# A change to a kernel

A Trainium2 kernel in Tile. Each change is traced through the code before it is run; then its result is given, and at the end why.

## The inputs

From the reference program:

~~~python
D_MODEL = 1024
BATCH = 1
SEQ = 256
DEPTH = 1
N_ATTN_HEADS = 8
HEAD_DIM = 64
D_ATTN = N_ATTN_HEADS * HEAD_DIM
MOBA_BLOCK = 256
MOBA_TOPK = 3
Q_CHUNK = 16
N_BUCKETS = 32
MAX_EXACT = N_BUCKETS // 2
MAX_DISTANCE = 128
D_LRU = D_MODEL // 2
N_LRU_BLOCKS = 8
LRU_BLOCK = D_LRU // N_LRU_BLOCKS
LRU_CONV_W = 4
LRU_C = 8.0
D_MIX = D_ATTN + D_LRU
D_IN_PROJ = 3 * D_ATTN + 2 * D_LRU
D_FF = 2816
FFN_CONV_W = 3
RMS_EPS = 1e-6
DEPTH_2 = 2
GRID_W = 64
NA_HEADS = 16
NA_HEAD_DIM = D_MODEL // NA_HEADS
NA_WIN_H = 8
NA_WIN_W = 16
MLA_HEADS = 16
MLA_Q_LORA = D_MODEL // 4
MLA_KV_LORA = D_MODEL // 8
MLA_NOPE = 64
MLA_ROPE = 32
MLA_V = 64
ROPE_THETA = 10000.0
Q_BLOCK = 128
FFN_DIM = 2816
N_EXPERTS = 8
TOP_K = 2
EXPERT_DIM = 1792
NORM_EPS = 1e-6
_drawn_inputs = setup_inputs
def setup_inputs(seed=0):
    out = dict(first_inputs(seed))
    for name, value in second_inputs(seed + 1).items():
        if name != "x":
            out[name + "_2"] = value
    return out
def setup_inputs(seed=0):
    import zlib
    import numpy as np
    out = dict(_drawn_inputs(seed))
    spreads = {}
    factors = {'b_r': 8.0,
     'b_i': 8.0,
     'b_conv_ffn': 3.061,
     'b_ada_2': 3.505,
     'na_rpb_2': 8.0,
     'mla_q_norm_2': 8.0,
     'mla_w_uq_2': 3.033,
     'mla_kv_norm_2': 8.0,
     'final_norm_2': 5.568}
    for name, (base, spread) in spreads.items():
        noise = np.random.default_rng([zlib.crc32(name.encode()), seed]).standard_normal(out[name].shape)
        drawn = base * np.exp(spread * noise) if base else spread * noise
        out[name] = __import__('jax').numpy.asarray(drawn.astype(out[name].dtype))
    for name, factor in factors.items():
        out[name] = (out[name] * factor).astype(out[name].dtype)
    return out
~~~

## The kernel

This version passes the check below. Parts that the changes do not touch are left out, as marked.

~~~python
import math
from contextlib import ExitStack, contextmanager
import numpy as np
import concourse.bass as bass
import concourse.tile as tile
from concourse import mybir
from concourse._compat import with_exitstack
F32 = mybir.dt.float32
F32R = mybir.dt.float32r
I32 = mybir.dt.int32
U32 = mybir.dt.uint32
AF = mybir.ActivationFunctionType
OP = mybir.AluOpType
AX = mybir.AxisListType
PSUM = bass.MemoryType.PSUM
DRAM = bass.MemoryType.DRAM
S, D = 256, 1024
KD = D // 128
# ... lines 19 to 23 left out
class Stream:
# ... lines 25 to 34 left out
        self.first = 0
        self.fences, self.fenced = (), 0
    def behind(self, *fences):
        self.fences, self.fenced = fences, 12
# ... lines 39 to 41 left out
        self.chunks.append(dict(tag=self.tag, dmas=dmas, tile=None, left=0))
        return len(self.chunks) - 1
    def add(self, items):
# ... lines 45 to 110 left out
    def next(self, hold=0):
        while True:
            self.ahead(hold)
            if self.pos >= self.done:
                self.prep()
            it = self.items[self.pos]
            self.pos += 1
            if it[0] == "f":
                it[2](it[3])
            self.popped += it[4]
            if it[0] == "w":
                return it[3]
    def flush(self):
        while self.pos < len(self.items) and self.items[self.pos][0] != "w":
            if self.pos >= self.done:
                self.prep()
            it = self.items[self.pos]
            self.pos += 1
            if it[0] == "f":
                it[2](it[3])
            self.popped += it[4]
# ... lines 132 to 141 left out
def consts():
    oh = np.zeros((32, 384), np.float32)
    oh[t5_index(), np.arange(384)] = 1.0
# ... lines 145 to 148 left out
    row, col = (t // 64).astype(np.float32), (t % 64).astype(np.float32)
# ... lines 150 to 153 left out
def model(ctx: ExitStack, tc: tile.TileContext, A, out, cap=128):
    nc = tc.nc
    V, SC, PE, GP, SP = nc.vector, nc.scalar, nc.tensor, nc.gpsimd, nc.sync
# ... lines 157 to 160 left out
    sh = pool("sh", 2)
    wk = pool("wk", 2)
    sm = pool("sm", 4)
    r1 = pool("r1", 4)
# ... lines 165 to 174 left out
    def pc():
        return psC.tile([128, 512], F32, name="pc")
# ... lines 177 to 189 left out
    W = Stream(tc, hp, lp, 6, r1, 4)
# ... lines 191 to 216 left out
    def plan_ada(layer, i):
# ... lines 218 to 223 left out
                ada_acc[0] = (late_pool[-1] if is_late else accp).tile([128, D], F32, name="acc")
# ... lines 225 to 244 left out
        def store_rows(ps):
# ... lines 246 to 249 left out
            row = sm.tile([KD, 128], F32, name="row")
            V.tensor_scalar(row, ps, float(plus1), None, OP.add)
            SP.dma_start(dr_ada[layer * 6 + index].rearrange("(k n) -> k n", k=KD), row)
        def finish(acc):
# ... lines 254 to 275 left out
            row = sm.tile([KD, 128], F32, name="row")
# ... lines 277 to 292 left out
        st.tag = "moe"
# ... lines 294 to 312 left out
    def phase(tag, make, adas=()):
        W.tag = tag
        ws = make()
# ... lines 316 to 349 left out
    xres = cst.tile([128, 2, D], F32, name="xres")
# ... lines 351 to 359 left out
    SC.activation(sm.tile([128, 1], F32, name="warm"), epsc, AF.Sqrt)
    g_pre_mix = bcast(A["g_pre_mix"])
    W.load()
    jp = cst.tile([128, 128], I32, name="jp")
    GP.iota(jp, pattern=[[1, 128]], base=0, channel_multiplier=-1)
    ident = cst.tile([128, 128], F32, name="ident")
    V.tensor_scalar(ident, jp, 0.0, None, op0=OP.is_equal)
    ones = cst.tile([128, 128], F32R, name="ones")
    V.tensor_scalar(ones, ident, 0.0, 1.0, op0=OP.mult, op1=OP.add)
# ... lines 369 to 412 left out
    def tokmm(acc, xT, k, w, first, last, ts=(0, 1), halves=2, n=512, o=0):
        for t in ts:
            xh, xl = (x[:, k, t * 128:(t + 1) * 128] for x in xT)
            ws = [[y[:, o + j * n:o + (j + 1) * n] for y in w] for j in range(halves)]
# ... lines 417 to 421 left out
    def warm(f=AF.Sqrt):
        d = sm.tile([128, 1], F32, name="warm")
        tc.keep_in_program_order(SC.activation(d, epsc, f))
    def rsqrt(ss, n, more=None):
        steps = rsqrt_steps(ss, n, more)
        for _ in range(2):
            next(steps)
        return next(steps)
    def rsqrt_steps(ss, n, more=None):
        y = sm.tile([128, 1], F32, name="ry")
        q = sm.tile([128, 1], F32, name="rq")
        u = sm.tile([128, 1], F32, name="ru")
        e = epsc
        if more is not None:
            e = sm.tile([128, 1], F32, name="re")
            V.tensor_scalar(e, more, 1.0 / n, EPS, OP.mult, OP.add)
            V.tensor_scalar(u, e, -0.5, None, OP.mult)
        yield
        SC.activation(y, ss, AF.Sqrt, scale=1.0 / n, bias=e)
        yield
        if more is not None:
            V.scalar_tensor_tensor(q, ss, -0.5 / n, u, op0=OP.mult, op1=OP.add)
        else:
            V.tensor_scalar(q, ss, -0.5 / n, -0.5 * EPS, OP.mult, OP.add)
        V.reciprocal(y, y)
        V.scalar_tensor_tensor(u, y, q, y, op0=OP.mult, op1=OP.mult)
        V.scalar_tensor_tensor(y, u, 1.5, y, op0=OP.add, op1=OP.mult)
        yield y
    def sumsq(junk, src):
        ss = sm.tile([128, 1], F32, name="ss")
        SC.activation(junk, src, AF.Square, accum_out=ss)
# ... lines 453 to 461 left out
    ssx = {}
    def square(t, j, again=False):
        if "junk" not in ssx:
            ssx["junk"] = cst.tile([128, 512], F32, name="junk")
        if j == 0 and not again:
            ssx[t] = sm.tile([128, 2], F32, name="ssx")
        SC.activation(ssx["junk"], xres[:, t, j * 512:(j + 1) * 512], AF.Square, accum_out=ssx[t][:, j:j + 1])
    def norm_r(t):
        return rsqrt(ssx[t][:, 1:2], D, ssx[t][:, 0:1])
    def norm_rows(t, scale, shift=None, r=None):
        r = norm_r(t) if r is None else r
        h = wk.tile([128, D], F32, name="h")
        for j in range(2):
            sl = slice(j * 512, (j + 1) * 512)
            V.scalar_tensor_tensor(h[:, sl], xres[:, t, sl], r, scale[:, sl], op0=OP.mult, op1=OP.mult)
            if shift is not None:
                (GP if (t, j) in ((0, 0), (0, 1)) else V).tensor_add(h[:, sl], h[:, sl], shift[:, sl])
        return h
    def keep_clock(n):
        if n:
            ps = pbc()
            for _ in range(n):
                tc.keep_in_program_order(PE.matmul(ps, lhsT=ones, rhs=ones[:, None, :].to_broadcast([128, 4, 128]),
                                                   start=True, stop=True))
    def norm_T(hT, scale, shift=None):
        for t in range(2):
            h = norm_rows(t, scale)
            for b in range(2):
# ... lines 490 to 502 left out
                fs = SC.copy(hi, ps)
                fv = V.tensor_sub(lo, ps, hi.bitcast(F32))
                if t == 0 and b == 0:
                    W.behind(fs, fv)
    def crossing(products, acc, g, scale, post):
        half = [slice(j * 512, (j + 1) * 512) for j in range(2)]
        tmp, h, ra, rx, ss = {}, {}, {}, {}, {}
        def times_g(t, j):
            if t not in tmp:
                tmp[t] = wk.tile([128, D], F32, name="h")
# ... lines 513 to 531 left out
        with in_order(PE, SC, V):
# ... lines 533 to 535 left out
            def sum_late():
                if late:
                    bank = pa()
                for i, (sum_rows, store_rows, row) in enumerate(late):
                    ps = bank[0:KD, i * 128:(i + 1) * 128]
                    sum_rows(row, ps)
                    stores.append(lambda f=store_rows, ps=ps: f(ps))
                late.clear()
            if post:
# ... lines 545 to 550 left out
                next(r), next(r)
                ra[0] = next(r)
# ... lines 553 to 555 left out
                square(0, 0)
                times_g(1, 1)
                square(0, 1)
                times_g(1, 0)
                rx0, r1 = x_r(0), None
                next(rx0), next(rx0)
                square_acc(1, 1)
                r1 = acc_r(1)
                next(r1), next(r1)
                rx[0] = next(rx0)
                rows_of(0, 0)
            else:
                for j in range(2):
                    times_g(0, j)
                    add_x(0, j)
                    square(0, j)
                sum_late()
                rx0 = x_r(0)
                next(rx0), next(rx0)
                times_g(1, 0)
                add_x(1, 0)
                square(1, 0)
                rx[0] = next(rx0)
                rows_of(0, 0)
            hT, shift, between, fill = yield
            banks = {}
            def shifts(t):
                for b in range(2):
                    banks[t, b] = ps = pbc().rearrange("p (j n) -> p j n", j=4)
                    if shift is not None:
                        for i, x in enumerate(shift):
                            PE.matmul(ps, lhsT=x, rhs=identr[:, b * 4:b * 4 + 4, None].to_broadcast([KD, 4, 128]),
                                      start=i == 0, stop=False)
            def turn(t, b):
                ps = banks[t, b]
                for j in range(4):
                    k = b * 4 + j
                    if shift is None:
                        PE.transpose(ps[:, j], h[t][:, k * 128:(k + 1) * 128], ident)
                    else:
                        PE.matmul(ps[:, j], lhsT=h[t][:, k * 128:(k + 1) * 128], rhs=ident, start=False, stop=j == 3,
                                  is_transpose=True)
            to = lambda t, b: [x[:, b * 4:b * 4 + 4, t * 128:(t + 1) * 128] for x in hT]
            head = lambda t, b: SC.copy(to(t, b)[0], banks[t, b])
            rest = lambda t, b: V.tensor_sub(to(t, b)[1], banks[t, b], to(t, b)[0].bitcast(F32))
            shifts(0)
            turn(0, 0)
            head(0, 0)
            if post:
                rows_of(0, 1)
                turn(0, 1)
                head(0, 1)
                ra[1] = next(r1)
                for j in range(2):
                    add_x(1, j)
                    square(1, j)
                rest(0, 0)
                rx1 = x_r(1)
                next(rx1), next(rx1)
                rest(0, 1)
            else:
                times_g(1, 1)
                add_x(1, 1)
                square(1, 1)
                rows_of(0, 1)
                turn(0, 1)
                rest(0, 0)
                rx1 = x_r(1)
                next(rx1), next(rx1)
                head(0, 1)
            for store in stores:
                store()
            shifts(1)
            if between:
                between()
            keep_clock(fill)
            rx[1] = next(rx1)
            rows_of(1, 0)
            rows_of(1, 1)
            for b in range(2):
                turn(1, b)
                fs = head(1, b)
            if not post:
                rest(0, 1)
            for b in range(2):
# ... lines 641 to 663 stand in the diff
                ws.append((k, w))
# ... lines 665 to 676 stand in the diff
        sums = sm.tile([128, 2], F32, name="sums")[:, :n]
        for i in range(n):
            if biases is not None:
                V.tensor_tensor_reduce(Ps[i], srcs[i], biases[i], scale=1.0, scalar=-3.0e38, op0=OP.add, op1=OP.max,
                                       accum_out=mx[:, i:i + 1])
            else:
                V.tensor_reduce(mx[:, i:i + 1], srcs[i], axis=AX.X, op=OP.max)
        V.tensor_scalar(mx, mx, -scale, None, OP.mult)
        for i in range(n):
            SC.activation(Ps[i], srcs[i] if biases is None else Ps[i], AF.Exp, bias=mx[:, i:i + 1], scale=scale,
                          accum_out=sums[:, i:i + 1])
        V.reciprocal(sums, sums)
        for i in range(n):
            V.tensor_scalar(Ps[i], Ps[i], sums[:, i:i + 1], None, OP.mult)
    def back(x, n):
        return x.rearrange("p (m n) -> p m n", n=n)[:, :, ::-1]
    def turn_P(P, pt, causal, rev):
        for h in range(2):
            ps = pbc()
            p3 = ps.rearrange("p (k t n) -> p k t n", k=2, t=2)
            for kt in range(2):
                for t in range(2):
                    if not (causal and kt > t):
                        PE.transpose(p3[:, kt, t], P[:, t, h, kt * 128:(kt + 1) * 128], ident)
# ... lines 701 to 704 left out
            else:
                SC.copy(*run(pt[:, h].rearrange("p k n -> p (k n)"), ps))
    def pv(pt, v, col, oT, i, causal):
        ps = pbc()
# ... lines 709 to 713 left out
        split_to(oT[0][:, i], oT[1][:, i], ps[:, :256])
    def attention(n, prepare, scores, softmax, v, oT, p, causal=False, rev=0, between={}, lead=1):
        Ps = {}
        qk = {i: prepare(i) for i in range(lead)}
        for i in range(n + 1):
            if i < n:
                sc = scores(i, qk.pop(i))
# ... lines 721 to 726 left out
            if i >= 1:
                pt = p.tile([128, 2, 2, 256], F32, name="pt")
                turn_P(Ps[i - 1], pt, causal, rev)
                pv(pt, v, (i - 1) * 128, oT, i - 1, causal)
    def scores3(ps, qh, ql, kh, kl):
        PE.matmul(ps, lhsT=qh, rhs=kh, start=True, stop=False)
        PE.matmul(ps, lhsT=qh, rhs=kl, start=False, stop=False)
        PE.matmul(ps, lhsT=ql, rhs=kh, start=False, stop=True)
    def qk_proj(p, hT, kpads, rev, qs=None):
        def f(i):
            ps = pbc()
            proj(ps[:, :256], hT)
            q = pair(p, [128, 256], "q") if qs is None else qs[i % len(qs)]
            if rev:
                split_to(*(x.rearrange("p (m n) -> p m n", n=rev) for x in q), back(ps[:, :256], rev), scale=0.125)
            else:
                split_to(*q, ps[:, :256], scale=0.125)
            ps = pbc()
            proj(ps[:, :256], hT)
            kp = kpads[i % len(kpads)]
            for h in range(2):
                sl = slice(h * 64, h * 64 + 64)
                split_to(kp[0][sl, h], kp[1][sl, h], ps[sl, :256])
            return q, kp
        return f
    def make_kpads(p, n=2):
        res = []
        for i in range(n):
            kp = (p.tile([128, 2, 256], F32R, name=f"kh{i}"), p.tile([128, 2, 256], F32R, name=f"kl{i}"))
            for k in kp:
                for h in range(2):
                    sl = slice(64 - h * 64, 128 - h * 64)
                    GP.memset(k[sl, h].bitcast(F32), 0.0)
            res.append(kp)
        return res
    def fill_na(neg):
        SP.dma_start(bass.AP(tensor=dr_na.tensor, offset=dr_na.offset, ap=[[3584, 128], [448, 8], [1, 448]]),
                     neg[:, None, :].to_broadcast([128, 8, 448]))
# ... lines 765 to 769 left out
        for c in [*range(8), *range(57, 64)]:
            st = min(max(c - 8, 0), 48)
            SP.dma_start(bass.AP(tensor=dr_na.tensor, offset=dr_na.offset + c * 7168 + st, ap=[[448, 16], [64, 7], [1, 16]]),
                         bass.AP(tensor=rpb.tensor, offset=rpb.offset + 4 * 31 + st - c + 15, ap=[[465, 16], [31, 7], [1, 16]]))
    def ffn(hT, p, act, resid, mid=None):
        acc = accs()
# ... lines 776 to 795 left out
        def products(t):
            for fj, w, e in last:
                tokmm(acc, fj, 0, w, False, e, ts=(t,))
# ... lines 799 to 802 left out
    with ExitStack() as ph:
# ... lines 804 to 901 left out
        with ExitStack() as ph2:
# ... lines 903 to 919 left out
            def scores(i, qk):
                (qh, ql), (kh, kl) = qk
                p0, p1 = pa(), pa()
# ... lines 923 to 940 left out
    with ExitStack() as ph:
# ... lines 942 to 945 left out
        late_pool.append(ph.enter_context(tc.tile_pool(name="late1", bufs=2)))
# ... lines 947 to 970 left out
    with ExitStack() as ph:
# ... lines 972 to 974 left out
        oT = pair(p, [128, KD, S], "oT")
# ... lines 976 to 989 left out
        acc, ws = [], []
# ... lines 991 to 1018 left out
        attention(8, qk_proj(q, hT, kpads, 0, qs), scores, softmax, v, oT, q, lead=2)
# ... lines 1020 to 1024 left out
    with ExitStack() as ph:
# ... lines 1026 to 1029 left out
        late_pool.append(ph.enter_context(tc.tile_pool(name="late2", bufs=1)))
# ... lines 1031 to 1043 left out
    moe_ph = ctx.enter_context(ExitStack())
    po = moe_ph.enter_context(tc.tile_pool(name="oh", bufs=1))
    oT = (po.tile([128, KD, S], F32R, name="oh"), po.tile([128, KD, S], F32R, name="ol"))
    with ExitStack() as ph:
# ... lines 1048 to 1056 left out
        kT = [[p.tile([128, 2, S], F32R, name=f"k{i}{x}") for x in "hl"] for i in range(2)]
        def turn(x, n, t, tmp):
            x1, x2 = x[:, :, 0::2], x[:, :, 1::2]
            cs, sn = (rope[:, t, u][:, None, :].to_broadcast([128, n, 16]) for u in range(2))
            V.tensor_mul(tmp[:, 0], x1, cs)
            V.tensor_mul(tmp[:, 1], x2, sn)
            V.tensor_mul(tmp[:, 2], x1, sn)
            V.tensor_mul(tmp[:, 3], x2, cs)
            V.tensor_sub(x1, tmp[:, 0], tmp[:, 1])
            V.tensor_add(x2, tmp[:, 2], tmp[:, 3])
        with ExitStack() as ph2:
            p0 = ph2.enter_context(tc.tile_pool(name="mla0", bufs=1))
            hT = pair(p0, [128, KD, S], "hT")
            wr0 = accp.tile([128, D], F32, name="acc")[:, :128].rearrange("p (u k e) -> p u k e", u=2, k=KD)
            SP.dma_start(wr0[:, 0], kview(A["moe_w_router_2"][0]))
            ws, kv = [], []
# ... lines 1073 to 1079 left out
            g_a1 = ada(1, 2)
            dn = [wk.tile([128, D], F32, name="h") for t in range(2)]
            for c0, c1, n in ((256, 384, 160), (0, 256, 256)):
                acc = [[pa()], [pa()]] if c0 == 0 else kv
                first = (((0, 1), range(3)),) if c0 == 0 else (((1,), range(2)), ((0, 1), (2,)))
                for ts, cs in (*first, ((0,), (3,)), ((1,), (3,))):
                    for c in cs:
                        if c == len(ws):
                            ws.append(W.next(hold=c))
                        for kk in range(2):
                            tokmm(acc, hT, 2 * c + kk, ws[c], c + kk == 0, 2 * c + kk == 7, ts=ts, halves=1, n=n,
                                  o=kk * 416 + c0)
                for t in range(2):
                    sl = slice(t * 128, (t + 1) * 128)
                    r = rsqrt(sumsq(ssx["junk"][:, c0:c1], acc[t][0][:, 0:c1 - c0]), c1 - c0)
                    V.scalar_tensor_tensor(dn[t][:, c0:c1], acc[t][0][:, 0:c1 - c0], r, qn[:, c0:c1],
                                           op0=OP.mult, op1=OP.mult)
                    ps = pc()
                    if c0 == 0:
                        for j in range(2):
                            PE.transpose(ps[:, j * 128:(j + 1) * 128], dn[t][:, j * 128:(j + 1) * 128], ident)
                        split_to(cT[0][:, 0:2, sl], cT[1][:, 0:2, sl], ps[:, :256].rearrange("p (j n) -> p j n", j=2))
                        continue
                    PE.transpose(ps[:, 0:128], dn[t][:, 256:384], ident)
                    split_to(cT[0][:, 2, sl], cT[1][:, 2, sl], ps[:, 0:128])
                    V.tensor_copy(dn[t][:, 384:416], acc[t][0][:, 128:160])
                    tmp = sm.tile([128, 4, 1, 16], F32, name="rt1")
                    turn(dn[t][:, 384:416].rearrange("p (o n) -> p o n", o=1), 1, t, tmp)
                    PE.transpose(ps[0:32, 128:256], dn[t][:, 384:416], ident)
                    for h in range(2):
                        split_to(kT[0][0][64:96, h, sl], kT[0][1][64:96, h, sl], ps[0:32, 128:256])
            k3 = wk.tile([128, 2, 2, S], F32R, name="h")
            kT.append([k3[:, 0], k3[:, 1]])
            q3 = wk.tile([128, 2, 2, S], F32R, name="h")
            for x in range(2):
                GP.tensor_copy(kT[1][x][64:96], kT[0][x][64:96].bitcast(F32))
                GP.tensor_copy(kT[2][x][64:96], kT[0][x][64:96].bitcast(F32))
            warm(AF.Exp)
        wv = W.next()
        acc = accs()
        tokmm(acc, [x[:, 2:3] for x in cT], 0, wv, True, True)
        for t in range(2):
            for j in range(2):
                (SC.copy if j else V.tensor_copy)(v[:, t, j * 512:(j + 1) * 512], acc[t][j])
        wr = po.tile([128, KD, 8], F32, name="wr")
        bias8 = po.tile([128, 8], F32, name="bias8")
        c8 = lambda i: mo_col[1, i][:, :, None].to_broadcast([128, KD, 8])
        V.tensor_mul(wr, wr0[:, 0], c8(4))
        V.tensor_mul(wr0[:, 1], wr0[:, 0], c8(3))
        ps = pc()
        for k in range(KD):
            PE.matmul(ps[:, 0:8], lhsT=ones.bitcast(F32), rhs=wr0[:, 1, k], start=k == 0, stop=k == KD - 1)
        V.tensor_copy(bias8, ps[:, 0:8])
        wn = W.next()
        q = ph.enter_context(tc.tile_pool(name="mla2", bufs=2))
        qTs = [pair(q, [128, 2, S], "qT") for _ in range(2)] + [(q3[:, 0], q3[:, 1])]
        qt = {}
        def prepare(i):
            if i % 2 == 0:
                w = W.next()
# ... lines 1140 to 1143 left out
                for t in range(2):
                    SC.copy(qt[0][:, t].rearrange("p h n -> p (h n)"), acc[t][0][:, :384])
                    tmp = q.tile([128, 4, 4, 16], F32, name="rt4")
                    turn(qt[0][:, t, :, 64:96], 4, t, tmp)
# ... lines 1148 to 1155 left out
            for h in range(2):
                for t in range(2):
                    PE.transpose(pq[0:96, (h * 2 + t) * 128:(h * 2 + t + 1) * 128], qt[0][:, t, 2 * (i % 2) + h], ident)
# ... lines 1159 to 1161 left out
        def scores(i, qk):
            (qh, ql), (kh, kl) = qk
            res = []
            for t in range(2):
                ps = pa()
                sl = slice(t * 128, (t + 1) * 128)
                for h in range(2):
                    scores3(ps[:, h * 256:(h + 1) * 256], qh[0:96, h, sl], ql[0:96, h, sl], kh[0:96, h], kl[0:96, h])
                res.append(ps)
            return res
        def softmax(i, sc, P):
            for t in range(2):
                softmax_rows([P[:, t, h] for h in range(2)], [sc[t][:, h * 256:(h + 1) * 256] for h in range(2)],
                             None, 96 ** -0.5)
        attention(8, prepare, scores, softmax, v, oT, q, lead=2)
    r2 = moe_ph.enter_context(tc.tile_pool(name="r2c", bufs=MOE_SLOTS))
    W.ring("moe", r2, MOE_SLOTS)
    W.load()
    mo_rows = ada(1, 4), ada(1, 3)
# ... lines 1181 to 1291 stand in the diff
                GP.tensor_mul(yacc[t], yacc[t], g)
                GP.tensor_add(xres[:, t], xres[:, t], yacc[t])
        def collect(g):
            rows = [q3.tile([128, KD, 2, 128], F32R, name="xT").rearrange("p (j a) x n -> p j (a x n)", j=2).bitcast(F32)
                    for t in range(2)]
            for t in range(2):
                for j in range(2):
                    GP.indirect_dma_start(out=rows[t][:, j], out_offset=None, in_=ykeep,
                                          in_offset=bass.IndirectOffsetOnAxis(ap=ij[:, t, j:j + 1], axis=0))
            def first(t):
                SC.activation(rows[t][:, 0], rows[t][:, 0], AF.Copy, scale=wj[:, t, 0:1])
            def half(t, j):
                sl = slice(j * 512, (j + 1) * 512)
                a, b = (rows[t][:, i, sl] for i in range(2))
                V.scalar_tensor_tensor(a, b, wj[:, t, 1:2], a, op0=OP.mult, op1=OP.add)
# ... lines 1307 to 1313 stand in the diff
                for u in range(2):
                    for t in range(2):
                        V.tensor_scalar(Sm[:, t, u], slots, posm[:, t, e0 + u:e0 + u + 1], None, OP.is_equal)
                xT = [q3.tile([128, KD, 2, 128], F32R, name="xT") for _ in range(2)]
                for u in range(2):
                    ex[e0 + u] = dict(e=e0 + u, xT=xT[u], last=None)
                def block(c):
                    ps = pc()
                    for x in range(2):
                        for t in range(2):
                            PE.matmul(ps[:, x * 256:(x + 1) * 256], lhsT=hr[x][:, t, c * 128:(c + 1) * 128],
                                      rhs=Sm[:, t].rearrange("p u n -> p (u n)"), start=t == 0, stop=t == 1)
                    p4 = ps.rearrange("p (x u n) -> p x u n", x=2, u=2)
                    for u in range(2):
                        SC.copy(xT[u][:, c], p4[:, :, u])
                def back_map(u):
                    ps = pc()
                    p3 = ps[:, :288].rearrange("p (t n) -> p t n", t=2)
                    for t in range(2):
                        PE.matmul(p3[:, t], lhsT=Sm[:, t, u], rhs=unit[:, t], start=True, stop=True)
                    ST = q3.tile([128, 2, 128], F32R, name="ST")
                    ws = q3.tile([128, 1], F32, name="ws")
                    SC.copy(ST, p3[:, :, 0:128])
                    V.tensor_reduce(ws, p3[:, :, 128 + e0 + u::8], axis=AX.XY, op=OP.add)
                    ex[e0 + u].update(ST=ST, ws=ws)
                return ([lambda c=c: block(c) for c in range(KD)]
                        + [lambda u=u: back_map(u) for u in range(2) if gate is None or e0 + u == 7])
            def turn_h(g):
                b0, n, E = g["b0"], g["n"], g["E"]
                ps = pc()
                for b in range(n):
                    PE.transpose(ps[:, b * 128:(b + 1) * 128], E["hm"][:, (b0 + b) * 128:(b0 + b + 1) * 128], ident)
# ... lines 1346 to 1348 left out
            def down(g, hold=0, late=None):
# ... lines 1350 to 1352 left out
                ws = []
                for b in range(g["n"]):
                    w = st.next(hold=hold + len(ws))
                    k = g["b0"] + b
                    if late is not None:
                        ws.append(w)
# ... lines 1359 to 1362 left out
                for j in range(2 if late is not None else 0):
                    for b, w in enumerate(ws):
                        tokmm([[E["y"][0][j]]], [x[:, b:b + 1] for x in g["hT"]], 0, w, False, b == g["n"] - 1, ts=(0,),
                              halves=1, o=j * 512)
                if g["b0"] + g["n"] == 14:
                    E["ysp"] = (hp.tile([128, D], F32R, name="whi"), lp.tile([128, D], F32R, name="wlo"))
                    for j in range(2):
                        sl = slice(j * 512, (j + 1) * 512)
                        if gate is not None and E["e"] < 7:
                            if j == 0:
                                E["yev"] = wk.tile([128, D], F32, name="h")
                            SC.copy(E["yev"][:, sl], E["y"][0][j])
# ... lines 1375 to 1377 left out
                        if E["last"] is not None:
                            yg = E["hm"][:, sl]
                            V.scalar_tensor_tensor(yg, E["y"][0][j], E["ws"], E["last"][:, sl],
                                                   op0=OP.mult, op1=OP.mult)
                            split_to(E["ysp"][0][:, sl], E["ysp"][1][:, sl], yg)
                            continue
                        SC.activation(E["ysp"][0][:, sl], E["y"][0][j], AF.Copy, scale=E["ws"])
                        V.scalar_tensor_tensor(E["ysp"][1][:, sl], E["y"][0][j], E["ws"],
                                               E["ysp"][0][:, sl].bitcast(F32), op0=OP.mult, op1=OP.subtract)
                    return E if gate is None or E["e"] == 7 else None
                return None
            def scatter(E):
                for j in range(2):
                    for t in range(2):
                        sl = slice(j * 512, (j + 1) * 512)
                        ps = pc() if E["last"] is None else pa()
                        for x in range(2):
                            PE.matmul(ps, lhsT=E["ST"][:, t], rhs=E["ysp"][x][:, sl], start=x == 0, stop=x == 1)
                        if E["last"] is not None:
                            V.tensor_add(xres[:, t, sl], xres[:, t, sl], ps)
                            square(t, j)
# ... lines 1399 to 1407 stand in the diff
                    b0 = 0
                    for j in range(4):
                        gu = [pa(), pa()]
                        if j == 0:
# ... lines 1412 to 1420 stand in the diff
                            if i == 4 and prev is not None:
                                turn_h(prev)
                            if i == 4 and j == 0 and e % 2 == 1 and e < 7:
                                ahead = gather(e + 1)
                            if gate is not None and e == 7 and (j, i) in when:
                                when.pop((j, i))()
                            ps = gu[i // 4][:, :448]
                            for kk in range(2):
                                k = 2 * (i % 4) + kk
                                xh, xl = (E["xT"][:, k, x] for x in range(2))
                                wh, wl = (x[:, kk * 448:(kk + 1) * 448] for x in w)
                                PE.matmul(ps, lhsT=xh, rhs=wh, start=k == 0, stop=False)
                                PE.matmul(ps, lhsT=xh, rhs=wl, start=False, stop=False)
                                PE.matmul(ps, lhsT=xl, rhs=wh, start=False, stop=k == KD - 1)
                            if i == 3:
                                SC.activation(E["hm"][:, sl], ps, AF.Silu)
                        if prev is not None:
# ... lines 1438 to 1441 left out
                        if j == 0 and e % 2 == 1 and e < 7:
                            steps = ahead
                        if gate is not None and e == 7 and j == 0:
                            g = ex[7]["last"] = gate()
                            both = collect(g)
                            when = {(2, 0): both[0][0], (2, 1): both[1][0], (2, 5): both[0][1], (3, 2): both[0][2]}
                fs, fv = turn_h(prev)
                if gate is not None:
                    st.behind(fs, fv)
                fin = down(prev, late=both[1][1:] if gate is not None else None)
                with tc.issue_after(st.last.ins):
                    warm()
                scatter(fin)
            with in_order(PE, SC, V):
                run()
        g_f1 = []
# ... lines 1458 to 1464 stand in the diff
        with tc.If(rv > cap):
            for t in range(2):
                V.memset(yacc[t], 0.0)
            W2 = Stream(tc, hp, lp, 6, r1, 4)
            W2.ring("moe", r2, MOE_SLOTS)
            plan_moe(W2)
            experts(W2, slot[:, 1], yacc=yacc)
            add_y(yacc, g_f1[0])
            for t in range(2):
                for j in range(2):
                    square(t, j, True)
        outv = out[0].rearrange("(t p) d -> p t d", p=128)
        for t in range(2):
            r = norm_r(t)
            for j in range(2):
                sl = slice(j * 512, (j + 1) * 512)
                V.scalar_tensor_tensor(yacc[t][:, sl], xres[:, t, sl], r, final_norm[:, sl], op0=OP.mult, op1=OP.mult)
                SP.dma_start(outv[:, t, sl], yacc[t][:, sl])
# ... lines 1483 to 1487 left out
def kernel(**inputs):
# ... lines 1489 to 1495 left out
    out = nc.dram_tensor("out_0_dram", (1, S, D), F32, kind="ExternalOutput").ap()
# ... lines 1497 to 1499 left out
~~~

## The check

Each version is built for the chip and then run in the instruction-level simulator with its race detector on. The run must end, and the outputs must be finite and agree with the reference within bounds. A version can fail by a data race, a semaphore race, a deadlock, NaN or inf, wrong values, a read of memory that it has not written, or a refusal by the build. The simulator fills memory that was never written with NaN and refuses most reads of bytes that still belong to an earlier tile. Tile gives a tile its slot at its first write; tiles of one tag take their slots in the order in which the code first writes them, while other ready work may be reordered; a deadlock over slots is found when the kernel is built.

## Change 1, to the kernel above

~~~diff
--- before.py
+++ after.py
@@ -641,23 +641,14 @@
                 fv = rest(1, b)
             W.behind(fs, fv)
         yield
-    def gated(g):
-        def f(acc, t):
-            tmp = wk.tile([128, D], F32, name="h")
-            for j in range(2):
-                sl = slice(j * 512, (j + 1) * 512)
-                V.tensor_mul(tmp[:, sl], acc[t][j], g[:, sl])
-                V.tensor_add(xres[:, t, sl], xres[:, t, sl], tmp[:, sl])
-                square(t, j)
-        return f
     def accs():
         return [[pa(), pa()], [pa(), pa()]]
-    def out_proj(oT, resid, more=0):
+    def out_proj(oT, resid):
         acc = accs()
         ws = []
         warm()
         for k in range(KD):
-            w = W.next(hold=len(ws) + (more if k >= KD - 3 else 0))
+            w = W.next(hold=len(ws))
             if k < KD - 3:
                 tokmm(acc, oT, k, w, k == 0, False)
             else:
@@ -665,12 +656,8 @@
         def products(t):
             for k, w in ws:
                 tokmm(acc, oT, k, w, False, k == KD - 1, ts=(t,))
-        if not more:
-            W.flush()
-            return resid(products, acc)
-        for t in range(2):
-            products(t)
-            resid(acc, t)
+        W.flush()
+        return resid(products, acc)
     def softmax_rows(Ps, srcs, biases, scale):
         n = len(Ps)
         mx = sm.tile([128, 2], F32, name="mx")[:, :n]
@@ -1181,111 +1168,164 @@
     p = moe_ph.enter_context(tc.tile_pool(name="moe", bufs=1))
     rt = p
     xrt = accp.tile([128, D], F32, name="acc").rearrange("p (b j n) -> p b j n", b=2, j=4)
-    lgT = [sh.tile([KD, 128], F32, name="shift" + x) for x in "hl"]
-    def route(t):
-        pr = pc()
-        for b in range(2):
+    unit = p.tile([128, 2, 144], F32R, name="unit")
+    V.tensor_copy(unit[:, :, 0:128], ident[:, None, :].to_broadcast([128, 2, 128]))
+    posm = p.tile([128, 2, 8], F32, name="posm")
+    over = p.tile([128, 1], I32, name="over")
+    slot = p.tile([128, 2, 128], F32, name="slot")
+    for i in range(2):
+        GP.iota(slot[:, i], pattern=[[1, 128]], base=i * cap + 1, channel_multiplier=0,
+                allow_small_or_imprecise_dtypes=True)
+        if cap < 128:
+            GP.memset(slot[:, i, cap:], -5.0)
+    tri = p.tile([128, 128], F32R, name="tri")
+    V.tensor_scalar(tri, jp, 0.0, None, op0=OP.is_gt)
+    io8 = p.tile([128, 8], F32, name="io8")
+    GP.iota(io8, pattern=[[1, 8]], base=0, channel_multiplier=0, allow_small_or_imprecise_dtypes=True)
+    last_products, last_acc = out_proj(oT, lambda f, acc: (f, acc))
+    W.flush()
+    with moe_ph as ph:
+        hr = []
+        sel = p.tile([128, 2, 8], F32R, name="sel")
+        lg = p.tile([128, 2, 8], F32, name="lg")
+        b3 = lambda x, n=8: x[:, :, None].to_broadcast([128, 2, n])
+        top = p.tile([128, 2, 8], F32, name="top")
+        ti = p.tile([128, 2, 8], U32, name="ti")
+        tf = p.tile([128, 2, 2], F32, name="tf")
+        oh = p.tile([128, 2, 2, 8], F32, name="oh2")
+        pr = p.tile([128, 2, 8], F32, name="pr")
+        sums = p.tile([128, 2], F32, name="sums")
+        w = p.tile([128, 2, 8], F32, name="w")
+        cnt = p.tile([128, 1], F32, name="cnt")
+        wj = p.tile([128, 2, 2], F32, name="wj")
+        ij = p.tile([128, 2, 2], I32, name="ij")
+        hx, tmp, rx = {}, {}, {}
+        def resid(t, j):
+            sl = slice(j * 512, (j + 1) * 512)
+            if j == 0:
+                tmp[t] = wk.tile([128, D], F32, name="h")
+            V.tensor_mul(tmp[t][:, sl], last_acc[t][j], g_a1[:, sl])
+            V.tensor_add(xres[:, t, sl], xres[:, t, sl], tmp[t][:, sl])
+        def turn(t, b):
             ps = pb()
             for j in range(4):
                 k = b * 4 + j
                 PE.transpose(ps[:, j * 128:(j + 1) * 128], xres[:, t, k * 128:(k + 1) * 128], ident)
-            xT = xrt[:, b]
-            SC.copy(xT, ps.rearrange("p (j n) -> p j n", j=4))
+            return ps
+        def turned(ps, b):
+            SC.copy(xrt[:, b], ps.rearrange("p (j n) -> p j n", j=4))
+        def route(t, b, pl):
             for j in range(4):
                 k = b * 4 + j
-                PE.matmul(pr[0:8, 0:128], lhsT=wr[:, k], rhs=xT[:, j], start=k == 0, stop=k == KD - 1)
-        V.tensor_copy(lgT[t], pr[0:8, 0:128])
-    out_proj(oT, gated(g_a1), more=2)
-    W.flush()
-    with moe_ph as ph:
-        hr = [po.tile([128, 2, D], F32R, name=x) for x in ("oh", "ol")]
-        unit = p.tile([128, 2, 144], F32R, name="unit")
-        V.tensor_copy(unit[:, :, 0:128], ident[:, None, :].to_broadcast([128, 2, 128]))
-        posm = p.tile([128, 2, 8], F32, name="posm")
-        over = p.tile([128, 1], I32, name="over")
-        slot = p.tile([128, 2, 128], F32, name="slot")
-        for i in range(2):
-            GP.iota(slot[:, i], pattern=[[1, 128]], base=i * cap + 1, channel_multiplier=0,
-                    allow_small_or_imprecise_dtypes=True)
-            if cap < 128:
-                GP.memset(slot[:, i, cap:], -5.0)
-        p0 = p
-        tri = p.tile([128, 128], F32R, name="tri")
-        V.tensor_scalar(tri, jp, 0.0, None, op0=OP.is_gt)
-        io8 = p.tile([128, 8], F32, name="io8")
-        GP.iota(io8, pattern=[[1, 8]], base=0, channel_multiplier=0, allow_small_or_imprecise_dtypes=True)
-        sel = p.tile([128, 2, 8], F32R, name="sel")
-        lg = p.tile([128, 2, 8], F32, name="lg")
-        pl = pc()
-        rs = []
-        for t in range(2):
-            route(t)
-            rs.append(norm_r(t))
-            PE.transpose(pl[:, t * 8:t * 8 + 8], lgT[t], ident[0:8, 0:8])
-            V.scalar_tensor_tensor(lg[:, t], pl[:, t * 8:t * 8 + 8], rs[t], bias8, op0=OP.mult, op1=OP.add)
-        warm(AF.Exp)
-        b3 = lambda x, n=8: x[:, :, None].to_broadcast([128, 2, n])
-        top = p.tile([128, 2, 8], F32, name="top")
-        ti = p.tile([128, 2, 8], U32, name="ti")
-        tf = p.tile([128, 2, 2], F32, name="tf")
-        for t in range(2):
+                PE.matmul(pl[:, t * 8:t * 8 + 8], lhsT=xrt[:, b, j], rhs=wr[:, k], start=k == 0, stop=k == KD - 1)
+        def logits(t, pl):
+            V.scalar_tensor_tensor(lg[:, t], pl[:, t * 8:t * 8 + 8], rx[t], bias8, op0=OP.mult, op1=OP.add)
             V.max(top[:, t], lg[:, t])
             V.max_index(ti[:, t], top[:, t], lg[:, t])
-        V.tensor_copy(tf, ti[:, :, 0:2])
-        oh = p.tile([128, 2, 2, 8], F32, name="oh2")
-        V.tensor_tensor(oh, io8[:, None, None, :].to_broadcast([128, 2, 2, 8]),
-                        tf[:, :, :, None].to_broadcast([128, 2, 2, 8]), OP.is_equal)
-        V.tensor_add(sel, oh[:, :, 0], oh[:, :, 1])
-        ps = pc()
-        PE.matmul(ps[:, 0:8], lhsT=tri, rhs=sel[:, 0], start=True, stop=True)
-        PE.matmul(ps[:, 8:16], lhsT=ones, rhs=sel[:, 0], start=True, stop=False)
-        PE.matmul(ps[:, 8:16], lhsT=tri, rhs=sel[:, 1], start=False, stop=True)
-        V.scalar_tensor_tensor(posm, ps[:, 0:16].rearrange("p (t e) -> p t e", t=2), 1.0, sel.bitcast(F32),
-                               op0=OP.add, op1=OP.mult)
-        for t in range(2):
-            h = norm_rows(t, *mo_rows, r=rs[t])
+        def row(t, j):
+            sl = slice(j * 512, (j + 1) * 512)
+            if t not in hx:
+                hx[t] = wk.tile([128, D], F32, name="h")
+            V.scalar_tensor_tensor(hx[t][:, sl], xres[:, t, sl], rx[t], mo_rows[0][:, sl], op0=OP.mult, op1=OP.mult)
+            V.tensor_add(hx[t][:, sl], hx[t][:, sl], mo_rows[1][:, sl])
+        def head(t, j):
+            sl = slice(j * 512, (j + 1) * 512)
+            SC.copy(hr[0][:, t, sl], hx[t][:, sl])
+        def rest(t, j):
+            sl = slice(j * 512, (j + 1) * 512)
+            V.tensor_sub(hr[1][:, t, sl], hx[t][:, sl], hr[0][:, t, sl].bitcast(F32))
+        def choose():
+            V.tensor_copy(tf, ti[:, :, 0:2])
+            V.tensor_tensor(oh, io8[:, None, None, :].to_broadcast([128, 2, 2, 8]),
+                            tf[:, :, :, None].to_broadcast([128, 2, 2, 8]), OP.is_equal)
+            V.tensor_add(sel, oh[:, :, 0], oh[:, :, 1])
+            ps = pc()
+            PE.matmul(ps[:, 0:8], lhsT=tri, rhs=sel[:, 0], start=True, stop=True)
+            PE.matmul(ps[:, 8:16], lhsT=ones, rhs=sel[:, 0], start=True, stop=False)
+            PE.matmul(ps[:, 8:16], lhsT=tri, rhs=sel[:, 1], start=False, stop=True)
+            row(1, 0)
+            head(1, 0)
+            V.scalar_tensor_tensor(posm, ps[:, 0:16].rearrange("p (t e) -> p t e", t=2), 1.0, sel.bitcast(F32),
+                                   op0=OP.add, op1=OP.mult)
+        def weigh():
+            V.tensor_sub(pr, lg, b3(top[:, :, 0]))
+            SC.activation(pr, pr, AF.Exp)
+            V.tensor_reduce(sums, pr, axis=AX.X, op=OP.add)
+            V.reciprocal(sums, sums)
+            V.tensor_mul(pr, pr, b3(sums))
+            V.tensor_mul(w, pr, sel.bitcast(F32))
+            V.tensor_reduce(sums, w, axis=AX.X, op=OP.add)
+            V.reciprocal(sums, sums)
+            V.tensor_mul(w, w, b3(sums))
+            V.tensor_copy(unit[:, :, 128:136], w)
+            V.tensor_sub(unit[:, :, 136:144], w, unit[:, :, 128:136].bitcast(F32))
+            ps = pc()
+            for t in range(2):
+                PE.matmul(ps[:, 0:8], lhsT=ones, rhs=sel[:, t], start=t == 0, stop=t == 1)
+            V.tensor_reduce(cnt, ps[:, 0:8], axis=AX.X, op=OP.max)
+            V.tensor_copy(over, cnt)
+            tmp4 = ssx["junk"][:, 0:32].rearrange("p (t j e) -> p t j e", t=2, j=2)
+            pj, mj = (ssx["junk"][:, o:o + 4].rearrange("p (t j) -> p t j", t=2) for o in (32, 36))
+            b4 = lambda x: x[:, :, None, :].to_broadcast([128, 2, 2, 8])
+            V.tensor_mul(tmp4, oh, b4(w))
+            V.tensor_reduce(wj, tmp4, axis=AX.X, op=OP.add)
+            V.tensor_mul(tmp4, oh, b4(posm))
+            V.tensor_reduce(pj, tmp4, axis=AX.X, op=OP.add)
+            V.tensor_scalar(mj, tf, 6.5, None, OP.is_lt)
+            V.scalar_tensor_tensor(mj, pj, cap + 0.5, mj, op0=OP.is_lt, op1=OP.mult)
+            V.tensor_mul(wj, wj, mj)
+            V.scalar_tensor_tensor(pj, tf, 128.0, pj, op0=OP.mult, op1=OP.add)
+            V.scalar_tensor_tensor(pj, pj, -1.0, mj, op0=OP.add, op1=OP.mult)
+            V.tensor_copy(ij, pj)
+        def routing(gather):
+            for t in range(2):
+                last_products(t)
+            hr.extend(po.tile([128, 2, D], F32R, name=x) for x in ("oh", "ol"))
             for j in range(2):
-                sl = slice(j * 512, (j + 1) * 512)
-                fs = SC.copy(hr[0][:, t, sl], h[:, sl])
-                fv = (GP if (t, j) in ((0, 0), (0, 1), (1, 1)) else V).tensor_sub(hr[1][:, t, sl], h[:, sl], hr[0][:, t, sl].bitcast(F32))
-        W.behind(fs, fv)
-        pr = p.tile([128, 2, 8], F32, name="pr")
-        sums = p.tile([128, 2], F32, name="sums")
-        V.tensor_sub(pr, lg, b3(top[:, :, 0]))
-        SC.activation(pr, pr, AF.Exp)
-        V.tensor_reduce(sums, pr, axis=AX.X, op=OP.add)
-        V.reciprocal(sums, sums)
-        V.tensor_mul(pr, pr, b3(sums))
-        w = p.tile([128, 2, 8], F32, name="w")
-        V.tensor_mul(w, pr, sel.bitcast(F32))
-        V.tensor_reduce(sums, w, axis=AX.X, op=OP.add)
-        V.reciprocal(sums, sums)
-        V.tensor_mul(w, w, b3(sums))
-        V.tensor_copy(unit[:, :, 128:136], w)
-        V.tensor_sub(unit[:, :, 136:144], w, unit[:, :, 128:136].bitcast(F32))
-        ps = pc()
-        for t in range(2):
-            PE.matmul(ps[:, 0:8], lhsT=ones, rhs=sel[:, t], start=t == 0, stop=t == 1)
-        cnt = p.tile([128, 1], F32, name="cnt")
-        V.tensor_reduce(cnt, ps[:, 0:8], axis=AX.X, op=OP.max)
-        V.tensor_copy(over, cnt)
+                resid(0, j)
+                square(0, j)
+            r0 = rsqrt_steps(ssx[0][:, 1:2], D, ssx[0][:, 0:1])
+            next(r0), next(r0)
+            rx[0] = next(r0)
+            pl = pc()
+            ps = [turn(0, b) for b in range(2)]
+            for b in range(2):
+                turned(ps[b], b)
+            for j in range(2):
+                resid(1, j)
+            square(1, 0)
+            row(0, 0)
+            route(0, 0, pl)
+            ps = turn(1, 0)
+            route(0, 1, pl)
+            turned(ps, 0)
+            ps = turn(1, 1)
+            square(1, 1)
+            logits(0, pl)
+            r1 = rsqrt_steps(ssx[1][:, 1:2], D, ssx[1][:, 0:1])
+            next(r1), next(r1)
+            turned(ps, 1)
+            rx[1] = next(r1)
+            head(0, 0)
+            for b in range(2):
+                route(1, b, pl)
+            logits(1, pl)
+            keep_clock(3)
+            choose()
+            keep_clock(6)
+            steps = gather(0)
+            rest(0, 0)
+            rest(1, 0)
+            for _ in range(2):
+                steps.pop(0)()
+            for t in range(2):
+                row(t, 1)
+                head(t, 1)
+            for t in range(2):
+                rest(t, 1)
+            return steps
         q2 = ph.enter_context(tc.tile_pool(name="moe2", bufs=2))
         q3 = ph.enter_context(tc.tile_pool(name="moe3", bufs=3))
-        tmp4 = ssx["junk"][:, 0:32].rearrange("p (t j e) -> p t j e", t=2, j=2)
-        pj, mj = (ssx["junk"][:, o:o + 4].rearrange("p (t j) -> p t j", t=2) for o in (32, 36))
-        wj = p.tile([128, 2, 2], F32, name="wj")
-        ij = p.tile([128, 2, 2], I32, name="ij")
-        b4 = lambda x: x[:, :, None, :].to_broadcast([128, 2, 2, 8])
-        V.tensor_mul(tmp4, oh, b4(w))
-        V.tensor_reduce(wj, tmp4, axis=AX.X, op=OP.add)
-        V.tensor_mul(tmp4, oh, b4(posm))
-        V.tensor_reduce(pj, tmp4, axis=AX.X, op=OP.add)
-        V.tensor_scalar(mj, tf, 6.5, None, OP.is_lt)
-        V.scalar_tensor_tensor(mj, pj, cap + 0.5, mj, op0=OP.is_lt, op1=OP.mult)
-        V.tensor_mul(wj, wj, mj)
-        V.scalar_tensor_tensor(pj, tf, 128.0, pj, op0=OP.mult, op1=OP.add)
-        V.scalar_tensor_tensor(pj, pj, -1.0, mj, op0=OP.add, op1=OP.mult)
-        V.tensor_copy(ij, pj)
         ykeep = dr.tile([7 * 128, D], F32, name="ykeep")
         def add_y(yacc, g):
             for t in range(2):
@@ -1307,7 +1347,7 @@
                 V.tensor_mul(a, a, g[:, sl])
                 V.tensor_add(xres[:, t, sl], xres[:, t, sl], a)
             return [[lambda t=t: first(t), lambda t=t: half(t, 0), lambda t=t: half(t, 1)] for t in range(2)]
-        def experts(st, slots, gate=None, yacc=None):
+        def experts(st, slots, gate=None, yacc=None, first=None):
             ex = {}
             def gather(e0):
                 Sm = q2.tile([128, 2, 2, 128], F32R, name="Sm")
@@ -1399,9 +1439,7 @@
                         else:
                             V.tensor_add(yacc[t][:, sl], yacc[t][:, sl], ps)
             def run():
-                steps = gather(0)
-                for _ in range(KD):
-                    steps.pop(0)()
+                steps = first(gather) if first else gather(0)
                 prev, fin, when = None, None, {}
                 for e in range(8):
                     E = ex[e]
@@ -1412,9 +1450,15 @@
                             E["hm"] = p.tile([128, EDIM], F32, name="hm")
                         sl = slice(j * 448, (j + 1) * 448)
                         for i in range(8):
+                            early = e == j == 0 and i < (3 if first else 4)
+                            if early:
+                                steps.pop(0)()
+                                steps.pop(0)()
                             w = st.next(hold=2 if e == 7 and j == 3 and i > 4 else 0)
-                            if steps and i % 2 == 0:
+                            if steps and i % 2 == 0 and not early:
                                 steps.pop(0)()
+                            if gate is not None and (e, j, i) == (0, 1, 0):
+                                weigh()
                             if i == 1 and fin is not None:
                                 scatter(fin)
                                 fin = None
@@ -1458,7 +1502,7 @@
         def last_gate():
             g_f1.append(ada(1, 5))
             return g_f1[0]
-        experts(W, slot[:, 0], last_gate)
+        experts(W, slot[:, 0], last_gate, first=routing)
         final_norm = bcast(A["final_norm_2"])
         yacc = [wk.tile([128, D], F32, name="h") for _ in range(2)]
         rv = nc.values_load(over[0:1, 0:1], min_val=0, max_val=S)
~~~

### Trace

1. The diff, hunk by hunk.
- Hunk 1 removes `gated` and the argument `more`. `out_proj` holds `len(ws)` weights.
- Hunk 2: `out_proj` always flushes and returns `resid(products, acc)`.
- Hunk 3 removes `lgT`. `unit`, `posm`, `over`, `slot`, `tri`, `io8` move ahead of `out_proj`. The last three k-products are deferred into `routing`. `hr` (tags "oh", "ol") is allocated inside `routing`. The router matmul swaps operands and writes `pl` directly. New `wk` "h" tiles are `tmp[t]` and `hx[t]`. The softmax moves to `weigh`. One `W.behind` goes.
- Hunk 4: `experts` gains `first`.
- Hunk 5: `run` no longer pops KD steps up front.
- Hunk 6 adds the `early` pops, and `weigh()` at (0,1,0).
- Hunk 7 passes `first=routing`.

2. `out_proj` and held weights. `hold` is 0 for k=0..5, 1 for k=6 and 2 for k=7. `ws` ends with k=5,6,7.
- `W.flush()` runs twice. It pops items only up to the next "w".
- `last_products(t)` runs for both t at the top of `routing`, before the first `st.next` of `run`.
- Can a ring slot of `ws` be rewritten before those products? `flush` calls `self.prep()` with no hold, but the body of `prep` is left out, so the printed lines do not decide this.

3. `hr` against `oT`. Pool `po` has `bufs=1`, so `hr` takes the slots of `oT`: KD·S·4 = 2·D·4 = 8192 bytes per partition each. The last reads of `oT` are in `last_products(1)`. The first write of `hr[0]` is `head(0, 0)`, which follows `hr.extend(...)` and both product calls. The release depends only on earlier PE work, so no cycle forms here.

4. The "h" slots (`wk`, 2 bufs).
- Order of first writes: `tmp[0]` in `resid(0,0)`, `tmp[1]` in `resid(1,0)`, `hx[0]` in `row(0,0)`, `hx[1]` in `row(1,0)` inside `choose`.
- `tmp[0]` and `tmp[1]` need the slots of `k3` and `q3`. Both are last read in attention, which precedes `out_proj`.
- `hx[0]` needs `tmp[0]` released. Its last access is the add in `resid(0,1)`, earlier on VectorE.
- `hx[1]` needs `tmp[1]` released after `resid(1,1)`, also earlier.
- The next "h" tile is `E["yev"]` at the end of expert 0. The last reads `rest(0,1)` and `rest(1,1)` are done before `routing` returns. At most two tiles are live.

5. PSUM inside `routing`.
- `last_acc` holds four `pa()` tiles until `resid(1,1)`. The next `pa()` is `gu`, after `routing` returns.
- `ps = [turn(0, b) for b in range(2)]` takes two `pb()` tiles before `turned` reads either. With one slot, the second transposes wait for a ScalarE copy that depends only on the first transposes, so that resolves.
- Then PE issues `route(0,0)`, `turn(1,0)`, `route(0,1)`, `turn(1,1)`. The slots these turns need are freed by `turned(ps[0],0)`, `turned(ps[1],1)` or `turned(ps,0)`, each written before the turn that needs it.
- `pl` is live from `route(0,0)` to `logits(1)`. No other `pc()` falls in that span, and `keep_clock(3)` comes after it.
- The pool sizes and `pbc` are left out.

6. The accumulation groups in `pl`.
- t=0 writes columns 0:8, with start at k=0 in `route(0,0)` and stop at k=7 in `route(0,1)`.
- t=1 writes columns 8:16 and starts only after both.
- The Trainium skill, "PSUM — Partial Sum Buffer", states that a first matmul clears the written-bits of its whole bank on its quadrants but leaves the data. The t=0 group is closed by then, so its sums survive.
- The interleaved `turn(1,0)` writes another live tile in another bank.
- `logits(0)` and `route(1,·)` share one tile, and Tile serialises that pair.

7. Operands and values of `route`.
- `lhsT=xrt[:, b, j]` is [128 features, 128 tokens] fp32 in SBUF. `rhs=wr[:, k]` is [128, 8] fp32. The output is [128 tokens, 8], the layout the removed transpose of `lgT` gave.
- Does a new block overwrite `xrt` too early? `turned(ps, 0)` for t=1 follows `route(0,0)`. `turned(ps, 1)` follows `route(0,1)`. Both come before `route(1,b)`.
- `turn(1,0)` reads `xres[:,1]` after both `resid(1,j)`.
- `rx[1]` follows `square(1,0)` and `square(1,1)`. The order of steps gives `e` and `u`, then the Sqrt into `y`, then the refinement. Two calls use two of four `sm` slots per tag, and `rx[0]` lasts to `row(0,1)`.

8. Gather steps, first call (`gate` set).
- `gather(0)` returns 8 blocks. It adds no `back_map`, since `e0 + u == 7` fails for 0 and 1.
- `Sm` reads `posm`, written in `choose`.
- `routing` pops blocks 0 and 1, which read `hr` columns 0:256. `head(0,0)`, `head(1,0)`, `rest(0,0)` and `rest(1,0)` wrote columns 0:512 before them.
- Six steps remain. i=0 pops blocks 2,3; i=1 pops 4,5; i=2 pops 6,7. Columns 512:1024 were written before the return.
- Matmuls at i read k=2i and 2i+1: k=0,1 at i=0, up to 6,7 at i=3, each already written.
- At i=4 `steps` is empty. 2+6 = 8 agrees with KD.

9. Gather steps, second call (`gate` None, `first` None). There are 10 steps. i=0..3 pop two blocks each, just ahead of their k. i=4 and i=6 pop the two `back_map` steps, which read `unit` written in the first call. `ws` and `ST` exist before `down` and `scatter` of expert 0.

10. The move of `weigh`.
- It runs once, at (0,1,0), and writes `unit[:, :, 128:144]`, `over`, `wj`, `ij`.
- First readers: `back_map(1)` of `gather(6)`, popped after e=5, j=0; `collect` at e=7; `values_load` after `experts`. All come later.
- The printed lines of `down` for e<7 do not read these names, and the `ykeep` store is left out.
- `tmp4`, `pj`, `mj` live in `junk` columns 0:40. Each is written inside `weigh` before it is read, and no `square` falls between.
- The local `w = st.next(...)` in `run` does not rebind the `w` that `weigh` sees.
- Its `pc()` tile is read at once by `tensor_reduce`. `Exp` between two `Silu` calls changes tables; the Trainium skill, "ScalarE: Activation LUTs", says the back end places the load.

11. Removed orderings and space.
- `W.behind(fs, fv)` only set fences for later stream work. The data dependencies remain with Tile.
- `warm(AF.Exp)` wrote a dummy tile.
- The tiles of `p` are the same set, and `lgT` is gone. `q2` and `q3` now open while `hx` and the held weights are live, but those sit in pools already open. The total cannot be formed.

12. Weighing. No traced read precedes its write, the step counts match in both calls, and every visible slot wait points backward in program order. The riskiest new access is `block(2)` to `block(7)` reading `hr` late; the `row`, `head` and `rest` loops before `return steps` close it. The remaining risk is a slot deadlock from the strict `in_order` region with the held weights of step 2, resting on lines left out. The forecast is a pass.

Verdict before the run: it passes the check (chance of passing: 72 in 100).

### Result

The version passed the check. It also gave the right result on a Trainium2 chip.

## Why change 1 passed

A near version read memory that it had not written, or went out of bounds:

~~~text
RuntimeError: Attempt to read data for sbuf tensor oh2_8524 (id: 1153) accessed memory that's potentially conflicting with
  - v_7341 (line 1038, id: 989)
~~~

From that version to this one:

~~~diff
--- before.py
+++ after.py
@@ -1327,19 +1327,4 @@
         q2 = ph.enter_context(tc.tile_pool(name="moe2", bufs=2))
         q3 = ph.enter_context(tc.tile_pool(name="moe3", bufs=3))
-        tmp4 = ssx["junk"][:, 0:32].rearrange("p (t j e) -> p t j e", t=2, j=2)
-        pj, mj = (ssx["junk"][:, o:o + 4].rearrange("p (t j) -> p t j", t=2) for o in (32, 36))
-        wj = p.tile([128, 2, 2], F32, name="wj")
-        ij = p.tile([128, 2, 2], I32, name="ij")
-        b4 = lambda x: x[:, :, None, :].to_broadcast([128, 2, 2, 8])
-        V.tensor_mul(tmp4, oh, b4(w))
-        V.tensor_reduce(wj, tmp4, axis=AX.X, op=OP.add)
-        V.tensor_mul(tmp4, oh, b4(posm))
-        V.tensor_reduce(pj, tmp4, axis=AX.X, op=OP.add)
-        V.tensor_scalar(mj, tf, 6.5, None, OP.is_lt)
-        V.scalar_tensor_tensor(mj, pj, cap + 0.5, mj, op0=OP.is_lt, op1=OP.mult)
-        V.tensor_mul(wj, wj, mj)
-        V.scalar_tensor_tensor(pj, tf, 128.0, pj, op0=OP.mult, op1=OP.add)
-        V.scalar_tensor_tensor(pj, pj, -1.0, mj, op0=OP.add, op1=OP.mult)
-        V.tensor_copy(ij, pj)
         ykeep = dr.tile([7 * 128, D], F32, name="ykeep")
         def add_y(yacc, g):
~~~

The change defers the write of `oh` (tile name "oh2") into `choose`, which runs only when `experts(W, slot[:, 0], last_gate, first=routing)` calls `routing`. Every reader must therefore be traced after that write. The readers `V.tensor_mul(tmp4, oh, b4(w))` and `V.tensor_mul(tmp4, oh, b4(posm))` now stand only in `weigh`. The line `if gate is not None and (e, j, i) == (0, 1, 0): weigh()` places them after `steps = first(gather)`, so after `choose` has written `oh`, `tf`, `sel` and `posm`.

The near version also kept the old copy of that block between the opening of `q3` and `ykeep`. There it is traced before `experts` is called, when nothing has written `oh`, `w`, `posm` or `tf`. The message names `oh2_8524` as the tensor read and `v_7341` as the owner of the bytes. It names no instruction; the read is likely `V.tensor_mul(tmp4, oh, b4(w))`, the block's first. In the kernel before the change, the same block was safe because `V.tensor_tensor(oh, ...)` came ahead of it in straight-line code.

The deciding rule comes from the check and the message: the simulator refuses most reads of bytes that still belong to an earlier tile, and this read was one of them. The order comes from the code. `weigh` rewrites `wj` and `ij` before `collect`, so the stale block may not have reached the output; the near version on a chip is not run.

The trace in hindsight. Steps 8 and 9 (2+6 = 8 blocks; 8 blocks plus 2 `back_map` steps) and step 10 (`weigh` at (0,1,0), ahead of its readers) carried the forecast. Step 10 followed the outputs of `weigh` and the `junk` columns but did not name `choose` as the writer of its inputs `oh` and `tf`, the order the near version broke. Step 12 ranked the late `hr` reads as riskiest instead. Steps 2, 5, 10 and 11 rested on left-out lines: `prep`, the PSUM pool sizes, the `ykeep` store and the space total. The result settles the held weights, the slot deadlock and the space for this build.

To carry over. When straight-line code is moved into closures that a later call runs, list each tile whose first write moved, and check that every reader, including any leftover copy in the enclosing body, is traced after the call that writes it.
